# A change to a kernel

A Trainium2 kernel in raw Bass. Each change is traced through the code before it is run; then its result is given, and at the end why.

## The inputs

From the reference program:

~~~python
D_MODEL = 1024
BATCH = 1
SEQ = 512
DEPTH = 1
EPS = 1e-6
CONV_WIDTH = D_MODEL
CONV_K = 3
GDN_HEADS = 8
GDN_DK = 128
GDN_DV = 128
GDN_CONV_K = 4
GDN_CHUNK = 64
GDN_QK = GDN_HEADS * GDN_DK
GDN_VW = GDN_HEADS * GDN_DV
D_FF = 256 * ((8 * D_MODEL // 3 + 255) // 256)
FFN_CONV_K = 3
IN_SPLITS = (CONV_WIDTH, CONV_WIDTH, CONV_WIDTH, GDN_QK, GDN_QK, GDN_VW, GDN_VW, GDN_HEADS, GDN_HEADS, D_MODEL, D_MODEL)
IN_WIDTH = sum(IN_SPLITS)
CHUNK = 64
HEAD_DIM = 64
POOL_WINDOWS = (2, 4, 8, 16)
POOL_WIDTH = D_MODEL // 4
POOL_GROUP = POOL_WIDTH // len(POOL_WINDOWS)
DSA_WIDTH = 3 * D_MODEL // 8
DSA_HEADS = DSA_WIDTH // HEAD_DIM
FOX_WIDTH = 3 * D_MODEL // 8
FOX_HEADS = FOX_WIDTH // HEAD_DIM
MIX_WIDTH = POOL_WIDTH + DSA_WIDTH + FOX_WIDTH
IDX_HEADS = 8
IDX_DIM = 32
DSA_TOPK_MAX = 256
DSA_QBLOCK = 32
FOX_QBLOCK = 128
RMS_EPS = 1e-6
IN_COLS = 2 * POOL_WIDTH + 4 * DSA_WIDTH + IDX_HEADS * IDX_DIM + IDX_DIM + IDX_HEADS + 4 * FOX_WIDTH + FOX_HEADS
def setup_inputs(seed=0):
    out = dict(first_inputs(seed))
    for name, value in second_inputs(seed + 1).items():
        if name != "x":
            out[name + "_2"] = value
    return out
def setup_inputs(seed=0):
    import zlib
    import numpy as np
    out = dict(_drawn_inputs(seed))
    spreads = {}
    factors = {'gdn_norm_g': 7.622, 'norm_ffn_g': 3.721, 'norm_g_2': 5.373, 'final_g_2': 2.808}
    for name, (base, spread) in spreads.items():
        noise = np.random.default_rng([zlib.crc32(name.encode()), seed]).standard_normal(out[name].shape)
        drawn = base * np.exp(spread * noise) if base else spread * noise
        out[name] = __import__('jax').numpy.asarray(drawn.astype(out[name].dtype))
    for name, factor in factors.items():
        out[name] = (out[name] * factor).astype(out[name].dtype)
    return out
~~~

## The kernel

This version passes the check below. Parts that the changes do not touch are left out, as marked.

~~~python
from contextlib import ExitStack
import concourse.bass as bass
from concourse import mybir
P = 128
F32 = mybir.dt.float32
F32R = mybir.dt.float32r
ALU = mybir.AluOpType
ACT = mybir.ActivationFunctionType
AX_X = mybir.AxisListType.X
ds = bass.ds
T = 512
TC = T // P
D = 1024
KD = D // P
HEADS = 8
FF = 2816
FB = FF // P
# ... lines 18 to 25 left out
YB_HI, YB_LO = 4 * KD, 5 * KD
MIX_HI, MIX_LO = 2 * KD, 3 * KD
FF_CUT = (12, 10)
# ... lines 29 to 35 left out
R_MIX_G = 0
R_CONV_A = 8
R_CONV_G = 32
R_FFN_G = 128
R_CONV_F = 136
# ... lines 41 to 44 left out
R_END = R_GDN_G + 1
PAR_DMAS = 12
N_RAW = 8
AB_COLS = 2 * HEADS
HX = 6
GROUPS = HX
IDX_HEADS = 8
TOPK = 128
FILL, TAKEN = -3.0e38, -3.3e38
B_PV, B_PG, B_DQ, B_DK, B_DV, B_DG, B_IQ = 0, 256, 512, 896, 1280, 1664, 2048
B_IK, B_IW, B_FQ, B_FK, B_FV, B_FG, B_FF = 2304, 2336, 2344, 2728, 3112, 3496, 3880
B_END = B_FF + HX
SEL_AT = [P * c * (c + 1) // 2 for c in range(TC + 1)]
THIN = B_FQ - B_IK + HX
THIN_LOW = P // 2
Z_UNITS = ([("thin", 0, 0), ("iq", 0, B_IQ), ("iq", 1, B_IQ + P)]
# ... lines 61 to 66 left out
E = 16
# ... lines 68 to 75 left out
def schedule():
    at = {}
# ... lines 78 to 105 left out
    first = [4 * Z_UNITS.index(("pv", b, B_PV + b * P)) + 5 for b in range(2)]
# ... lines 107 to 111 left out
    for slot in sorted(todo):
        for _, e in sorted(todo[slot], key=lambda x: x[0]):
# ... lines 114 to 139 left out
        self.at, self.base, self.n, self.per = self.base + self.n, self.base + self.n + i * per, 0, per
# ... lines 141 to 143 left out
def hybrid_block_kernel(nc, x, norm_mix_g, w_in, conv_a_w, gdn_conv_w, gdn_A_log, gdn_dt_bias, gdn_norm_g,
                        w_a_out, w_b_out, w_o, norm_ffn_g, w_up, ffn_conv_w, w_down, norm_final_g,
                        w_in_2, norm_g_2, pool_w_2, pool_scale_2, fox_bf_2, w_out_2, final_g_2, out):
    with ExitStack() as ctx:
        def sb(name, shape, dt=F32):
            return ctx.enter_context(nc.sbuf_tensor(name, shape, dt))
        def sem(name):
            return ctx.enter_context(nc.semaphore(name))
        S = sb("S", [P, P])
        ident = sb("ident", [P, P])
# ... lines 154 to 164 left out
        ide = sb("ide", [P, E])
        warm = sb("warm", [P, TC])
        hm = sb("hm", [P, 2])
        par = sb("par", [P, R_END])
# ... lines 169 to 173 left out
        ss = sb("ss", [P, 4, TC])
# ... lines 175 to 180 left out
        raw = sb("raw", [P, 4, KD * P])
        whi = sb("whi", [P, 2, KD * P], F32R)
        wlo = sb("wlo", [P, 2, KD * P], F32R)
# ... lines 184 to 187 left out
        kc = sb("kc", [P, T])
# ... lines 189 to 198 left out
        AT = sb("AT", [P, TC, P])
# ... lines 200 to 202 left out
        ob = sb("ob", [P, TC, P])
# ... lines 204 to 224 left out
        def slot(n):
            return act_a[:, n, :] if n < SLOTS_A else act_b[:, n - SLOTS_A, :]
        def flat(t):
            return t[:].rearrange("p c j -> p (c j)")
# ... lines 229 to 235 left out
        relu = (flat(Yb), zs[:], qc[:], kc[:])
        prob = (qc[:], kc[:], flat(Yb), zs[:])
        sg = (vc, cx)
        ot = ca
        def half_tanh(n):
            return flat(AT) if n < 3 else gate[:, 7, :]
        pTs = ([pT[:, j, :] for j in range(TC)], [flat(Ui), flat(Ti), ob[:].rearrange("p c j -> p (c j)"), pT_odd[:]])
        pvb = flat(KT)
        wins = ((flat(QT), flat(dec)), (flat(LT), flat(AT)))
        gb = ctx.enter_context(nc.psum_tensor("gb", [P, 4, T], F32))
        gd = ctx.enter_context(nc.psum_tensor("gd", [P, 4, T], F32))
# ... lines 247 to 252 left out
        xin = gate[:].rearrange("p (c a) t -> p c (a t)", c=TC)
        prow = Kt[:].rearrange("p c j -> p (c j)")
        scaled = (flat(ob), flat(Yb))
        token_row, final_row = wk[:, 0:T], wk[:, T:2 * T]
        first_row = zs[:]
        def x_bank(k):
# ... lines 259 to 266 stand in the diff
            return ap.unsqueeze(2).to_broadcast([P, TC, P])
        def over(ap):
            return ap.unsqueeze(1).to_broadcast([P, TC, P])
        def row_at(m):
            at = TC * (m * (E - 1) - m * (m - 1) // 2)
            return flat(Ti)[:, at:at + TC * (E - 1 - m)].rearrange("p (c i) -> p c i", c=TC)
# ... lines 273 to 279 left out
        def unit_bank(u):
            return gb[:, u % 4 if u < 4 else u % 2, :]
        def scores(c, i):
            at = (TC - 1) * P if c == 0 else 0
            return (gb[:, 2 + i, :] if c % 2 == 0 else gd[:, i, :])[:, at:at + (c + 1) * P]
        raw_landed = [sem(f"raw_landed{i}") for i in range(4)]
        hi_ready = sem("hi_ready")
        split_ready = sem("split_ready")
        unit_done = sem("unit_done")
        out_read = sem("out_read")
        x_landed = [sem(f"x_landed{i}") for i in range(KD // 2)]
# ... lines 291 to 295 left out
        x_turned = sem("x_turned")
        xT_ready = sem("xT_ready")
        par_turned = sem("par_turned")
        par_ready = sem("par_ready")
# ... lines 300 to 306 left out
        raw_hi = sem("raw_hi")
        raw_lo = sem("raw_lo")
        x_squared = sem("x_squared")
# ... lines 310 to 313 left out
        ab_ready = sem("ab_ready")
        ab_turned = sem("ab_turned")
        abt_ready = sem("abt_ready")
        ab_exp = sem("ab_exp")
        ab_g = sem("ab_g")
# ... lines 319 to 436 left out
        N_AB = 0
        N_B = 1
        N_C1 = N_B + 8 * HEADS
        N_C2 = N_C1 + KD
        N_D = N_C2 + 2 * KD
        N_UP = [N_D + KD, 0]
        N_DN = [N_UP[0] + 2 * FF_CUT[0], 0]
        N_UP[1] = N_DN[0] + 2 * KD
        N_DN[1] = N_UP[1] + 2 * FF_CUT[1]
# ... lines 446 to 451 stand in the diff
        R_UP = [R_D + KD, R_D + KD + FF_CUT[0] + KD]
        R_DN = [R_UP[0] + FF_CUT[0], R_UP[1] + FF_CUT[1]]
        B_COLS = (A_K, A_Q, A_GA, A_CG, A_V, A_XV, A_BG, A_Z)
        block = ctx.enter_context(nc.Block())
        @block.sync
        def _(sp):
            def load(n, i, src, k=KD):
                if not isinstance(n, int) or n >= 4:
                    sp.wait_ge(split_ready, n - 3)
                dst = raw[:, i % 4, 0:k * P].rearrange("p (k n) -> p k n", k=k)
                sp.dma_start(dst, src).then_inc(raw_landed[i % 4], 16)
            xv = x[0].rearrange("(c p) d -> p c d", p=P)
            def load_x(i):
                cols = slice(2 * P * i, 2 * P * (i + 1))
                sp.dma_start(xin[:, :, cols], xv[:, :, cols]).then_inc(x_landed[i], 16)
# ... lines 467 to 470 left out
            sp.dma_start(thin(raw[:, N_AB, :]), w_in_v[:, :, A_AB:A_AB + AB_COLS]).then_inc(raw_landed[N_AB], 16)
            for i in range(2, KD // 2):
                load_x(i)
            load(N_B, N_B, w_in_v[:, :, B_COLS[0]:B_COLS[0] + P])
# ... lines 475 to 487 left out
            for src, at, n in ((gdn_A_log, 0, 8), (gdn_dt_bias, 8, 8), (fox_bf_2, 16, 6)):
                sp.dma_start(rows8[:, at:at + n], src.to_broadcast([P, n])).then_inc(par_landed, 16)
# ... lines 490 to 501 left out
            def turned_out(h):
                sp.wait_ge(o_rows, h + 1)
                dst = o_dram[:, :].rearrange("(r j) (c b i) -> j c r b i", j=B, c=TC, i=B)
                for b in range(P // B):
                    sp.dma_start(dst[:, :, :, b, :], kc[b * B:b * B + B, :].rearrange("j (c r i) -> j c r i", c=TC, i=B)).then_inc(
# ... lines 507 to 621 left out
            for u, (what, g, c) in enumerate(Z_UNITS):
# ... lines 623 to 627 left out
                if what == "thin":
                    sp.wait_ge(split_ready, n - 3)
# ... lines 630 to 652 left out
            for i, k in enumerate(W_ORDER):
# ... lines 654 to 658 left out
                sp.wait_ge(split_ready, n - 3)
                sp.dma_start(raw[:, n % 4, :], w_out_2[0, k * P:k * P + P, :]).then_inc(raw_landed[n % 4], 16)
# ... lines 661 to 665 left out
        def _(pe):
            def unit(n, i, b, k0, rhs_hi, rhs_lo, kn=KD, first=True, last=True, parts=1, ready=None, high=None, packed=False):
                pe.wait_ge(split_ready, n + 1)
                todo = []
                for k in range(kn):
                    hi = whi[:, i % 2, k * P:k * P + P]
                    lo = wlo[:, i % 2, k * P:k * P + P]
                    a, c = slot(rhs_hi + k0 + k), slot(rhs_lo + k0 + k)
                    todo += [(hi, a), (hi, c)] if packed else [(hi, a), (lo, a), (hi, c)]
                each = len(todo) // parts
                per = len(todo) // kn
                for m, (l, r) in enumerate(todo):
                    if high and m % per == 0:
                        pe.wait_ge(high[0], high[1] + m // per + 1)
                    if ready and m % per == (per - 1 if high else 0):
                        pe.wait_ge(ready[0], ready[1] + m // per + 1)
                    ins = pe.matmul(gb[:, b, :], l, r, start=(first and m == 0), stop=(last and m == len(todo) - 1))
                    if m == len(todo) - 1:
                        ins.then_inc(unit_done, 1)
                    if (m + 1) % each == 0:
                        yield
            def whole(*a, **k):
                for _ in unit(*a, **k):
                    pass
            def norm_turn(squares, start, stop, b=0):
                for c in range(TC):
                    ins = pe.matmul(gd[:, b, c * P:c * P + P], squares[:, c * P:c * P + P], ident[:], start=(start and c == 0),
                                    stop=(stop and c == TC - 1), is_transpose=True, skip_group_check=True)
                return ins
            def norm_spread(n, factors=4, b=1):
                pe.wait_ge(xr_ready, n + 1)
                for c in range(TC):
                    ins = pe.transpose(gd[:, b, c * P:c * P + P], rr[:, factors, c:c + 1].to_broadcast([P, P]), ident[:])
                ins.then_inc(norm_turned, 1)
            pe.wait_ge(masks_ready, 1)
            def turn_gains():
                pe.wait_ge(mix_landed, 16)
                pe.transpose(gd[:, 1, 0:KD], prow[0:KD, 0:P], ident[0:KD, 0:KD]).then_inc(par_turned, 1)
            def turn_x(k):
                if k % 2 == 0:
                    pe.wait_ge(x_landed[k // 2], 16)
                if k >= 5:
                    pe.wait_ge(raw_lo, k - 4)
                for c in range(TC):
                    ins = pe.transpose(x_bank(k)[:, c * P:c * P + P], xin[:, c, k * P:k * P + P], ident[:])
                ins.then_inc(x_turned, 1)
            def thin_products(k):
# ... lines 713 to 724 stand in the diff
            turn_gains()
            for k in range(1, 6):
                turn_x(k)
            thin_products(0)
            thin_products(1)
# ... lines 730 to 752 stand in the diff
                for c in range(TC):
                    ins = pe.transpose(gd[:, 1, c * P:c * P + P], sm[:, 5, c:c + 1].to_broadcast([P, P]), ident[:])
                ins.then_inc(gcum_done, 1)
            def key_products(h):
                pe.wait_ge(conv_silu, 3 * h + 1)
                for c in range(TC):
                    ins = pe.matmul(gd[:, 3, c * P:c * P + P], KT[:, c, :], KT[:, c, :], start=True, stop=True)
# ... lines 760 to 766 left out
            def step(g, h):
# ... lines 768 to 814 left out
                elif 19 <= g <= 29:
# ... lines 816 to 831 left out
                    else:
# ... lines 833 to 840 left out
                        pe.matmul(gd[:, 1, 0:P], AT[:, c, :], vn[:], start=True, stop=True).then_inc(av_done, 1)
            def head(h, peeled):
                for s in range(8):
                    if peeled and s == 0:
# ... lines 845 to 849 left out
                    elif not peeled:
                        free, count = ((conv_done, 3 * h), (cg_ready, h), (ya_ready, h), (z_ready, h))[s]
                        pe.wait_ge(free, count)
                    elif s == 3:
                        pe.wait_ge(ab_ready, 1)
                    if s == 6:
                        pe.wait_ge(lts_ready, h + 1)
                    if peeled:
                        u = unit(N_B + 8 * h + s, N_B + s, s % 4, 0, YB_HI, YB_LO, parts=4)
                    else:
                        u = unit(N_B + 8 * h + s, N_B + s, s % 4, 0, H_HI, H_LO, parts=4,
# ... lines 861 to 866 stand in the diff
                            pe.matmul(gd[:, 0, P:P + HEADS * TC], ones[:], sm[:, 0, 0:HEADS * TC],
                                      start=True, stop=True).then_inc(gcum_done, 1)
                        if s >= 3:
                            g = (s - 3) * 4 + m
                            step(g - 1 if peeled and g < 19 else g, h)
                        elif not peeled:
                            step(20 + s * 4 + m, h - 1)
                        if peeled and (s, m) == (2, 1):
                            decay_products()
                        if (s, m) == ((2, 2) if peeled else (2, 1)):
                            key_products(h)
                        if (s, m) == ((5, 0) if peeled else (4, 3)):
# ... lines 879 to 881 left out
                    for _ in u:
                        pass
# ... lines 884 to 886 left out
            for j in range(KD):
# ... lines 888 to 891 left out
                u = unit(N_C1 + j, N_C1 + j, j % 4, 0, YA_HI, YA_LO, parts=4, ready=(ya_lo, 0) if j == 0 else None)
                for m in range(4):
                    next(u)
                    if j < 3:
                        step(20 + j * 4 + m, HEADS - 1)
                for _ in u:
                    pass
            with pe.Fori(0, KD // 2) as i:
                for q in range(2):
# ... lines 901 to 903 left out
                    whole(N_C2 + 4 * i + 2 * q + 1, N_C2 + 2 * q + 1, 2 * q + 1, 0, YB_HI, YB_LO)
# ... lines 905 to 907 left out
            def down(f, i, crossed=False):
                kh = FF_CUT[f] // 2
                for m, (q, s) in enumerate(DOWN_CROSSED if crossed else DOWN):
# ... lines 911 to 916 left out
                    whole(N_DN[f] + 4 * i + m, N_DN[f] + m, q,
                          s * kh, FF_HI, FF_LO, kn=kh, first=(s == 0), last=(s == 1),
                          ready=(up_lo, f * FF_CUT[0] + kh) if q == 0 and s == 1 else None)
            def ups(f, i, opening):
                for q in range(2):
                    for s in range(2):
# ... lines 923 to 928 left out
                        first = opening and q == s == 0
                        u = unit(N_UP[f] + 4 * i + 2 * q + s, N_UP[f] + 2 * q + s, 2 * q + s, 0, H_HI, H_LO, parts=4,
                                 ready=(h_ready, KD) if first else None, high=(hn_hi, KD) if first else None)
# ... lines 932 to 959 left out
            def beside(e):
# ... lines 961 to 979 left out
                elif what == "four":
                    _, n, c, h = e
# ... lines 982 to 996 left out
                elif what == "s":
                    _, c, t = e
                    g, i = t // 2, t % 2
                    first, second = score_groups(t)
# ... lines 1001 to 1016 left out
                elif what == "t":
                    _, c, t = e
# ... lines 1019 to 1039 left out
                elif what == "pool":
# ... lines 1041 to 1044 left out
                    pe.matmul(gb[:, 2 + b, :], pw[:, b, :], wins[b][0], start=True, stop=True).then_inc(pool_done, 1)
            for u in range(len(Z_UNITS)):
                if u >= 4:
                    pe.wait_ge(z_read, u - 1 if u >= 6 else u - 3)
                p = unit(N_Z + u, N_Z + u, u % 4 if u < 4 else u % 2, 0, H_HI, H_LO, parts=4,
                         ready=(h_ready, 2 * KD) if u == 0 else None, high=(hn_hi, 2 * KD) if u == 0 else None,
# ... lines 1051 to 1072 left out
            def products(i, c):
                n, k = N_W + i, W_ORDER[i]
                hi = act_a[:, MIX_HI + k, c * P:c * P + P]
                lo = act_a[:, MIX_LO + k, c * P:c * P + P]
# ... lines 1077 to 1087 left out
            pe.wait_ge(split_ready, N_W + 1)
# ... lines 1089 to 1091 left out
            pe.wait_ge(split_ready, N_W + 2)
# ... lines 1093 to 1097 left out
            for i in range(2):
                products(i, 0)
                products(i, 1).then_inc(unit_done, 1)
            for i in range(2, KD - 2):
                pe.wait_ge(split_ready, N_W + i + 1)
# ... lines 1103 to 1105 left out
                ins.then_inc(unit_done, 1)
            pe.wait_ge(split_ready, N_W + KD - 1)
# ... lines 1108 to 1110 left out
            pe.wait_ge(split_ready, N_W + KD)
# ... lines 1112 to 1118 left out
        def _(sc):
            def split(n, i, k=KD):
                sc.wait_ge(raw_landed[i % 4], (n + 4 - i % 4) * 4)
                if not isinstance(n, int) or n >= 2:
                    sc.wait_ge(unit_done, n - 1)
                if isinstance(n, int) and n == N_Z:
                    sc.activation(thin_part(whi[:, i % 2, :], 0), thin_part(raw[:, i % 4, :], 0), ACT.Copy).then_inc(hi_ready, 1)
                else:
# ... lines 1127 to 1158 stand in the diff
                              scale=par[:, R_MIX_G + k:R_MIX_G + k + 1]).then_inc(hn_hi, 1)
            def output(h, s):
                if isinstance(h, int) and h == 0 and s < N_RAW:
                    sc.wait_ge(out_scaled, s + 1)
                else:
                    sc.wait_ge(unit_done, N_B + 8 * h + s + 1)
            def decay_exps():
# ... lines 1166 to 1175 left out
            def query_squares(h):
                sc.wait_ge(conv_silu, 3 * h + 2)
                if not (isinstance(h, int) and h == 0):
                    sc.wait_ge(o_rows, h)
                sc.activation(ob[:], QT[:], ACT.Square).then_inc(sq_ready, 1)
            def scale_rows(h):
                sc.wait_ge(lp_ready, h + 1)
                for c in range(TC):
                    ins = sc.activation(LT[:, c, :], LT[:, c, :], ACT.Copy, scale=rr[:, R_B2, c:c + 1])
                ins.then_inc(lts_ready, 1)
            def values_in(h):
                sc.wait_ge(v_put, 80 * h + 80)
                sc.wait_ge(klen_ready, h + 1)
                for c in range(TC):
                    ins = sc.activation(Vt[:, c, :], Vt[:, c, :], ACT.Copy, scale=rr[:, R_KLEN, c:c + 1])
                    if c in (0, TC - 1):
                        ins.then_inc(vtok_ready, 1)
            def step(g, h):
# ... lines 1194 to 1200 left out
                elif 19 <= g <= 29:
                    c = (g - 18) // 3
                    what = (g - 18) % 3
                    if what == 0:
                        sc.wait_ge(rhs_ready, 3 * h + c)
                        sc.activation(ob[:, c, :], gd[:, 0, P:2 * P], ACT.Copy, scale=hc[:, C_E + c:C_E + c + 1]).then_inc(qs_ready, 1)
                    elif what == 1:
                        sc.wait_ge(vn_done, 4 * h + c + 1)
                        if c < TC - 1:
                            sc.activation(vd[:], gd[:, 3, 0:P], ACT.Copy,
                                          scale=rr[:, R_BKD, c:c + 1]).then_inc(vd_ready, 1)
                        sc.activation(vn[:], gd[:, 3, 0:P], ACT.Copy, scale=rr[:, R_B2, c:c + 1]).then_inc(vn_ready, 1)
                elif g == 30:
                    sc.wait_ge(o_ready, 4 * h + 4)
                    sc.activation(osq_t, flat(ob), ACT.Square).then_inc(osq_ready, 1)
# ... lines 1216 to 1219 left out
            def first_tap(h, s):
# ... lines 1221 to 1224 left out
                sc.activation(dst[:], gb[:, s % 4, :], ACT.Copy, scale=hw[:, 4 * b + 3:4 * b + 4]).then_inc(tap_first, 1)
            def gate_in(h):
                output(h, 2)
                sc.activation(gate[:, ds(h, 1), :].rearrange("p a t -> p (a t)"), gb[:, 2, :], ACT.Tanh,
                              scale=0.5).then_inc(ga_ready, 1)
            def cg_in(h):
# ... lines 1231 to 1233 left out
                sc.activation(cx[:], gb[:, 3, :], ACT.Copy).then_inc(cg_copied, 1)
            def z_in(h):
                sc.wait_ge(unit_done, N_B + 8 * h + 8)
# ... lines 1237 to 1239 left out
                sc.activation(zs[:], gb[:, 3, :], ACT.Silu).then_inc(z_ready, 1)
# ... lines 1241 to 1255 left out
            def filter_first():
                sc.wait_ge(cg_ready, 1)
                sc.activation(ca[:], cx[:], ACT.Copy, scale=hw[:, 14:15]).then_inc(ca_first, 1)
            def level(g):
# ... lines 1260 to 1274 left out
                elif g == 17:
                    sc.wait_ge(z_done, 3)
                    z = gd[rows(0, 2), 2, 0:2 * P].rearrange("p (c i) -> p c i", c=TC)
                    sc.activation(Ui[rows(0, 2), :, rows(2, 2)], z, ACT.Copy, scale=-1.0).then_inc(u_ready, 1)
# ... lines 1279 to 1366 left out
            with sc.Fori(0, KD // 2) as i:
                for q in range(2):
                    sc.wait_ge(unit_done, N_C2 + 4 * i + 2 * q + 1)
                    sc.activation((qc, kc)[q][:], gb[:, 2 * q, :], ACT.Tanh, scale=0.5).then_inc(gb_tanh, 1)
                    split(N_C2 + 4 * i + 2 * q + 2, N_C2 + 2 * q + 2)
                    sc.wait_ge(mix_ready, 2 * i + q + 1)
                    sc.activation(act_a[:, ds(2 * i + (MIX_HI + q), 1), :].rearrange("p a t -> p (a t)"), (qc, kc)[q][:],
                                  ACT.Copy, scale=0.5).then_inc(mix_hi, 1)
                    split(N_C2 + 4 * i + 2 * q + 3, N_C2 + 2 * q + 3)
            for j in range(KD):
# ... lines 1377 to 1379 left out
                sc.activation(act_a[:, H_HI + j, :], xT[:, j, :], ACT.Copy,
                              scale=par[:, R_FFN_G + j:R_FFN_G + j + 1]).then_inc(hn_hi, 1)
# ... lines 1382 to 1387 left out
            for f in range(2):
                def up_turn(i, last=False):
                    for q in range(2):
                        for s in range(2):
# ... lines 1392 to 1395 left out
                            sc.activation(dst[:], scaled[s], ACT.Copy,
                                          scale=par[:, ds(2 * i + (R_CONV_F + 2 * 2 * FB + s * FB + f * FF_CUT[0] + q), 1)]
# ... lines 1398 to 1415 left out
                else:
                    for j in range(KD):
# ... lines 1418 to 1420 left out
                        sc.activation(act_a[:, H_HI + j, :], xT[:, j, :], ACT.Copy,
                                      scale=par[:, R_G2 + j:R_G2 + j + 1]).then_inc(hn_hi, 1)
# ... lines 1423 to 1428 left out
            def z_out(u):
                what, g, _ = Z_UNITS[u]
                if what == "v":
                    sc.wait_ge(unit_done, N_Z + u + 1)
# ... lines 1433 to 1445 left out
            def beside(e):
# ... lines 1447 to 1461 left out
                elif what == "log_f":
                    sc.wait_ge(iw_split, 1)
                    sc.activation(sm[:, 3, 0:HX * TC], sm[:, 2, 0:HX * TC], ACT.Exp, scale=-1.0).then_inc(f_exp, 1)
                elif what == "turn_f":
                    sc.wait_ge(f_turned, 1)
                    sc.activation(frow[:], gd[0:HX, 2, :], ACT.Copy, scale=-1.0).then_inc(f_rows, 1)
                elif what == "four":
                    _, n, c, h = e
# ... lines 1470 to 1480 left out
                elif what == "exp":
                    _, c, t = e
# ... lines 1483 to 1492 left out
                elif what == "weigh":
                    _, c, t = e
# ... lines 1495 to 1498 left out
                    sc.activation(p, p, ACT.Copy, scale=small[:, 24 + k:25 + k]).then_inc(p_ready, 1)
                elif what == "t":
                    _, c, t = e
# ... lines 1502 to 1534 left out
            for c in range(TC):
# ... lines 1536 to 1539 left out
                src = gb[:, 2 * c:2 * c + 2, :] if c < 2 else gd[:, 2 * c - 4:2 * c - 2, :]
# ... lines 1541 to 1546 left out
                              accum_out=small[:, 19 + half:20 + half]).then_inc(osq, 1)
            sc.wait_ge(orr, TC)
            sc.wait_ge(outs_ready, TC)
            sc.activation(outs[:, TC - 1, 0:T], outs[:, TC - 1, 0:T], ACT.Copy,
                          scale=small[:, 36 + TC - 1:36 + TC]).then_inc(outs_ready, 1)
        @block.vector
        def _(dve):
# ... lines 1554 to 1563 stand in the diff
                                      thin_part(whi[:, i % 2, :], 0).bitcast(F32), ALU.subtract).then_inc(split_ready, 1)
                else:
                    dve.tensor_tensor(wlo[:, i % 2, 0:k * P], raw[:, i % 4, 0:k * P],
                                      whi[:, i % 2, 0:k * P].bitcast(F32), ALU.subtract).then_inc(split_ready, 1)
            def log1p(e, s, t, out_):
                link(dve.tensor_scalar(s, e, 2.0, None, ALU.add))
                link(dve.reciprocal(s, s))
# ... lines 1571 to 1580 left out
            dve.tensor_reduce(ide[:], ident[:].rearrange("p (b e) -> p e b", e=E), AX_X, ALU.add)
            link(dve.tensor_reduce(sixteenths, ident[:].rearrange("p (b e) -> p b e", e=E), AX_X, ALU.add))
            dve.tensor_reduce(hm[:], sixteenths.rearrange("p (b i) -> p i b", i=2), AX_X, ALU.add)
            def sum_positions(b=0):
                link(dve.tensor_reduce(ss[:, b // 2, :], bank(gd[:, b, :]), AX_X, ALU.add))
            def mean_square():
                return dve.tensor_scalar(rr[:, 0, :], ss[:, 0, :], 1.0 / D, EPS, ALU.mult, ALU.add)
            def raw_low(k):
                dve.wait_ge(raw_hi, k + 1)
                dve.scalar_tensor_tensor(slot(YB_LO + k), x_bank(k), par[:, R_MIX_G + k:R_MIX_G + k + 1],
                                         slot(YB_HI + k).bitcast(F32), ALU.mult, ALU.subtract).then_inc(raw_lo, 1)
            def token_squares(c):
                junk = (cx, ca, vc, qc)[c][:]
                return dve.tensor_tensor_reduce(junk, xin[:, c, 0:T], xin[:, c, 0:T], 1.0, 0.0, ALU.mult, ALU.add,
                                                ss[:, 0, c:c + 1])
# ... lines 1596 to 1624 stand in the diff
            link(dve.tensor_tensor(abt, bank(gd[:, 0, :])[:, :, 0:AB_COLS],
                                   rr[:, 4, :].unsqueeze(2).to_broadcast([P, TC, AB_COLS]), ALU.mult))
            hct = lambda ap: ap.rearrange("p (h c) -> p h c", c=TC)
            link(dve.tensor_tensor(hct(sm[:, 1, 0:32]), abt[:, :, 0:HEADS].rearrange("p c h -> p h c"),
                                   rows8[:, HEADS:2 * HEADS].unsqueeze(2).to_broadcast([P, HEADS, TC]), ALU.add))
            link(dve.tensor_copy(hct(sm[:, 2, 32:64]), abt[:, :, HEADS:2 * HEADS].rearrange("p c h -> p h c")))
            link(dve.tensor_scalar(sm[:, 2, 0:32], sm[:, 1, 0:32], -1.0, None, ALU.mult))
# ... lines 1632 to 1638 left out
            dve.scalar_tensor_tensor(hct(sm[:, 0, 0:32]), hct(sm[:, 1, 0:32]), -1.0,
                                     sm[:, 4, 0:HEADS].unsqueeze(2).to_broadcast([P, HEADS, TC]),
                                     ALU.mult, ALU.mult).then_inc(ab_g, 1)
            def norm_gains():
                link(dve.tensor_tensor(par[:, R_G2:R_G2 + KD], par[:, R_G2:R_G2 + KD], par[:, R_FIN_G:R_FIN_G + KD], ALU.mult))
                dve.tensor_scalar(par[:, R_G2:R_G2 + KD], par[:, R_G2:R_G2 + KD], float(D) ** 0.5, None, ALU.mult)
                dve.tensor_scalar(par[:, R_GDN_G:R_GDN_G + 1], par[:, R_GDN_G:R_GDN_G + 1], float(P) ** 0.5, None, ALU.mult)
            for b in range(3):
                dve.tensor_copy(htaps[:, :, 4 * b:4 * b + 4],
                                par[:, R_CONV_G:R_CONV_G + 96].rearrange("p (k b h) -> p h b k", k=4, b=3)[:, :, b, :])
            link(dve.tensor_copy(htaps[:, :, 12:15],
                                 par[:, R_CONV_A:R_CONV_A + 24].rearrange("p (k h) -> p h k", k=3)))
            def decay_sums():
# ... lines 1652 to 1654 left out
                dve.tensor_tensor(sm[:, 7, 0:32], gd[:, 0, P:P + 32], sm[:, 5, 0:32], ALU.subtract).then_inc(gcum_sb, 1)
            def decay_columns():
                dve.wait_ge(cols_exp, 1)
                cols = lambda at: hcols[:, :, at:at + TC]
# ... lines 1659 to 1701 left out
            def query_rows(h):
                dve.wait_ge(kk_done, 2 * h + 2)
                dve.tensor_tensor(AT[:], bank(gd[:, 3, :]), dec[:], ALU.mult).then_inc(lt_ready, 1)
# ... lines 1705 to 1716 left out
            def query_total(h):
                dve.wait_ge(q_put, 80 * h + 80)
                dve.tensor_reduce(ss[:, 1, :], q_sums.rearrange("p (b c) -> p c b", c=TC), AX_X, ALU.add).then_inc(ss_ready, 1)
# ... lines 1720 to 1726 left out
            def step(g, h):
# ... lines 1728 to 1737 left out
                elif g == 13:
                    dve.wait_ge(z_done, 3 * h + 1)
                    z = gd[:, 2, 0:P].rearrange("p (c i) -> p c i", c=TC)
                    dve.tensor_tensor(Up[:, :, E:B], Up[:, :, E:B], z[:, :, 0:E], ALU.subtract).then_inc(u_ready, 1)
# ... lines 1742 to 1763 left out
                elif 19 <= g <= 29:
# ... lines 1765 to 1772 left out
                    elif what == 2:
                        if c == 0:
                            dve.wait_ge(av_done, 4 * h + c + 1)
                            dve.tensor_copy(ob[:, 0, :], gd[:, 1, 0:P]).then_inc(o_ready, 1)
                        else:
# ... lines 1778 to 1783 left out
                            dve.tensor_tensor(ob[:, c, :], gd[:, 1, 0:P], ob[:, c, :], ALU.add).then_inc(o_ready, 1)
                elif g == 30:
                    dve.wait_ge(osq_ready, h + 1)
                    dve.tensor_reduce(ss[:, 2, :], bank(osq_t), AX_X, ALU.add).then_inc(oss_ready, 1)
                elif g == 31:
                    dve.wait_ge(or_ready, h + 1)
                    link(dve.tensor_tensor(ob[:], ob[:], wide(rr[:, 5, :]), ALU.mult))
                    dve.wait_ge(conv_silu, min(3 * h + 4, 3 * HEADS) if isinstance(h, int) else 3 * h + 4)
                    dve.transpose(kc[:], flat(ob)).then_inc(o_rows, 1)
# ... lines 1793 to 1800 left out
            def yb_low(h):
                dve.wait_ge(yb_hi, h + 1)
                dve.tensor_tensor(act_b[:, ds(h + (YB_LO - SLOTS_A), 1), :].rearrange("p a t -> p (a t)"), yb,
                                  act_b[:, ds(h + (YB_HI - SLOTS_A), 1), :].rearrange("p a t -> p (a t)").bitcast(F32),
                                  ALU.subtract).then_inc(yb_lo, 1)
# ... lines 1806 to 1812 left out
            def conv(h, i):
                dve.wait_ge(tap_first, 3 * h + i + 1)
                dst, b, at = ((kc, 1, 0), (qc, 0, 1), (vc, 2, 0))[i]
# ... lines 1816 to 1821 left out
            def rescale(u):
                dve.wait_ge(row_kept, 1)
                dve.wait_ge(unit_done, N_B + u + 1)
                dve.tensor_tensor(gb[:, u % 4, :], gb[:, u % 4, :], first_row, ALU.mult).then_inc(out_scaled, 1)
                dve.wait_ge(out_scaled, u + 1)
            def norm_low(k):
                dve.wait_ge(hn_hi, k + 1)
                dve.scalar_tensor_tensor(act_a[:, H_LO + k, :], scaled_x(k), par[:, R_MIX_G + k:R_MIX_G + k + 1],
                                         act_a[:, H_HI + k, :].bitcast(F32), ALU.mult, ALU.subtract).then_inc(h_ready, 1)
            def xv_gate(h):
                dve.wait_ge(unit_done, N_B + 8 * h + 6)
                dve.wait_ge(cg_copied, h + 1)
                dve.tensor_tensor(cx[:], gb[:, 1, :], cx[:], ALU.mult).then_inc(cg_ready, 1)
# ... lines 1835 to 1839 left out
            def bg_in(h):
                dve.wait_ge(unit_done, N_B + 8 * h + 7)
                dve.tensor_tensor(ca[:], ca[:], gb[:, 2, :], ALU.mult).then_inc(ya_ready, 1)
            def ya_low(h):
                dve.wait_ge(ya_hi, h + 1)
                dve.tensor_tensor(act_a[:, ds(h + YA_LO, 1), :].rearrange("p a t -> p (a t)"), ca[:],
                                  act_a[:, ds(h + YA_HI, 1), :].rearrange("p a t -> p (a t)").bitcast(F32),
                                  ALU.subtract).then_inc(ya_lo, 1)
# ... lines 1848 to 1958 left out
            for j in range(KD):
# ... lines 1960 to 1971 left out
                dve.wait_ge(unit_done, N_C1 + j + 1)
# ... lines 1973 to 1976 left out
            with dve.Fori(0, KD // 2) as i:
                for q in range(2):
                    split(N_C2 + 4 * i + 2 * q + 2, N_C2 + 2 * q + 2)
                    m = (qc, kc)[q]
                    dve.wait_ge(unit_done, N_C2 + 4 * i + 2 * q + 2)
                    dve.wait_ge(gb_tanh, 2 * i + q + 1)
                    dve.scalar_tensor_tensor(m[:], m[:], 1.0, gb[:, 2 * q + 1, :], ALU.add, ALU.mult).then_inc(out_read, 1)
# ... lines 1984 to 1987 left out
                    dve.scalar_tensor_tensor(act_a[:, ds(2 * i + (MIX_LO + q), 1), :].rearrange("p a t -> p (a t)"), m[:], 0.5,
                                             act_a[:, ds(2 * i + (MIX_HI + q), 1), :].rearrange("p a t -> p (a t)").bitcast(F32),
                                             ALU.mult, ALU.subtract).then_inc(mix_lo, 1)
                    split(N_C2 + 4 * i + 2 * q + 3, N_C2 + 2 * q + 3)
            for j in range(KD):
                dve.wait_ge(unit_done, N_D + j + 1)
                dve.tensor_tensor(xT[:, j, :], xT[:, j, :], gb[:, j % 4, :], ALU.add).then_inc(out_read, 1)
# ... lines 1995 to 1997 left out
                dve.scalar_tensor_tensor(act_a[:, H_LO + j, :], xT[:, j, :], par[:, R_FFN_G + j:R_FFN_G + j + 1],
                                         act_a[:, H_HI + j, :].bitcast(F32), ALU.mult, ALU.subtract).then_inc(h_ready, 1)
# ... lines 2000 to 2004 left out
            for f in range(2):
                def up_turn(i, last=False):
                    for q in range(2):
                        for s in range(2):
                            j = 2 * i + (f * FF_CUT[0] + q)
                            dst = ((qc, kc), (vc, cx))[q][s]
                            dve.wait_ge(unit_done, N_UP[f] + 4 * i + 2 * q + s + 1)
                            dve.tensor_tensor(scaled[s], gb[:, 2 * q + s, :], flat(Vt), ALU.mult).then_inc(up_scaled, 1)
                            split(N_UP[f] + 4 * i + 2 * q + s + 2, N_UP[f] + 2 * q + s + 2)
                            dve.wait_ge(up_first, 2 * j + s + 1)
                            for a in range(1, 3):
                                at = R_CONV_F + (2 - a) * 2 * FB + s * FB + f * FF_CUT[0] + q
# ... lines 2017 to 2022 left out
                            if s == 1:
# ... lines 2024 to 2030 left out
                                dve.tensor_tensor(act_b[:, ds(2 * i + (FF_LO - SLOTS_A + q), 1), :].rearrange("p a t -> p (a t)"), g[:],
                                                  act_a[:, ds(2 * i + (FF_HI + q), 1), :].rearrange("p a t -> p (a t)").bitcast(F32),
                                                  ALU.subtract).then_inc(up_lo, 1)
# ... lines 2034 to 2040 left out
                def down(i, q, last=False, crossed=False):
# ... lines 2042 to 2046 left out
                    dve.wait_ge(unit_done, N_DN[f] + 4 * i + 2 * q + (3 if crossed and q == 0 else 2))
                    xj = xT[:, ds(2 * i + q, 1), :].rearrange("p a t -> p (a t)")
                    dve.tensor_tensor(xj, xj, gb[:, q, :], ALU.add).then_inc(out_read, 1)
# ... lines 2050 to 2057 left out
                else:
                    for j in range(KD):
                        down(j // 2, j % 2, last=j == KD - 1, crossed=j < 2)
                        dve.wait_ge(hn_hi, 2 * KD + j + 1)
                        dve.scalar_tensor_tensor(act_a[:, H_LO + j, :], xT[:, j, :], par[:, R_G2 + j:R_G2 + j + 1],
                                                 act_a[:, H_HI + j, :].bitcast(F32),
                                                 ALU.mult, ALU.subtract).then_inc(h_ready, 1)
# ... lines 2065 to 2070 left out
            dve.scalar_tensor_tensor(rr[:, 1, :], rr[:, 0, :], EPS * D, ss[:, 1, :], ALU.mult, ALU.add).then_inc(xss_ready, 1)
            def beside(e):
                what = e[0]
                if what == "turn_iw":
# ... lines 2075 to 2079 left out
                    iw_at, ff_at, scale = B_IW - B_IK, THIN - HX, float(IDX_HEADS) ** -0.5
# ... lines 2081 to 2107 left out
                elif what == "score":
                    _, n, c, h = e
# ... lines 2110 to 2122 left out
                elif what == "round":
                    _, r, c = e
# ... lines 2125 to 2129 left out
                elif what == "s":
                    _, c, t = e
# ... lines 2132 to 2147 left out
                elif what == "weigh":
                    _, c, t = e
# ... lines 2150 to 2171 left out
            def low(i, k):
                dve.wait_ge(m_hi, i + 1)
                dve.tensor_tensor(act_a[:, MIX_LO + k, :], ot[:], act_a[:, MIX_HI + k, :].bitcast(F32),
                                  ALU.subtract).then_inc(m_lo, 1)
            def z_out(u):
                what, g, _ = Z_UNITS[u]
# ... lines 2178 to 2180 left out
                dve.wait_ge(unit_done, N_Z + u + 1)
# ... lines 2182 to 2187 left out
                def scale(dst, rows=slice(0, P), factor=1.0):
# ... lines 2189 to 2267 left out
            for c in range(TC - 1):
                dve.wait_ge(orr, c + 1)
                src = gb[:, 2 * c:2 * c + 2, :] if c < 2 else gd[:, 2 * c - 4:2 * c - 2, :]
# ... lines 2271 to 2278 left out
        def _(pool):
# ... lines 2280 to 2284 left out
            link(pool.memset(ident[:], 0.0))
            pool.affine_select(out=ident[:], in_=ident[:], pattern=[[-1, P]], compare_op=ALU.not_equal, fill=1.0,
# ... lines 2287 to 2296 left out
            link(pool.memset(mhalf[:], -0.5))
            keep(triu[:], ones[:], [[1, P]], 0, -1)
            keep(negT[:], negT[:], [[1, P]], 0, -1, fill=NEG)
            def model_norm(norm):
                pool.wait_ge(xss_ready, norm + 1)
                pool.tensor_tensor(rr[:, 4, :], rr[:, 0, :], mhalf[:], ALU.pow).then_inc(xr_ready, 1)
            link(pool.tensor_tensor(rr[:, 4, :], eps_one[:], mhalf[:], ALU.pow))
# ... lines 2304 to 2310 stand in the diff
                scale_x(k)
            def head_a(h):
                pool.wait_ge(b2_ready, h + 1)
                pool.tensor_tensor(rr[:, R_BKD, :], hc[:, C_BKD:C_BKD + TC], rr[:, 1, :], ALU.mult)
                link(pool.tensor_tensor(rr[:, 2, :], rr[:, 0, :], mhalf[:], ALU.pow))
                pool.tensor_tensor(rr[:, R_KLEN, :], rr[:, 0, :], rr[:, 2, :], ALU.mult).then_inc(klen_ready, 1)
                pool.wait_ge(klen_ready, h + 1)
                for m in range(E - 1):
# ... lines 2319 to 2323 left out
                    pool.tensor_tensor(Ue[:, :, m + 1:E], Ue[:, :, m + 1:E], elt[:, :, 0:n],
                                       ALU.subtract).then_inc(el_done, 1)
                    pool.wait_ge(el_done, (E - 1) * h + m + 1)
                if isinstance(h, int) and h == 0:
# ... lines 2328 to 2330 left out
            def head_b(h):
                pool.wait_ge(ss_ready, h + 1)
                link(pool.tensor_tensor(rr[:, 6, :], ss[:, 1, :], eps_one[:], ALU.add))
                link(pool.tensor_tensor(rr[:, 6, :], rr[:, 6, :], eps_head[:], ALU.mult))
                pool.wait_ge(oss_ready, h + 1)
                link(pool.tensor_tensor(rr[:, 5, :], ss[:, 2, :], rr[:, 6, :], ALU.add))
# ... lines 2337 to 2396 left out
            pool.wait_ge(split_ready, POOL_SPLITS[0])
            for n in range(N_Z + 9, N_W):
                pool.wait_ge(hi_ready, n + 1)
                if n in POOL_SPLITS:
                    pool.tensor_tensor(wlo[:, n % 2, :], raw[:, n % 4, :], whi[:, n % 2, :].bitcast(F32),
                                       ALU.subtract).then_inc(split_ready, 1)
# ... lines 2403 to 2433 left out
~~~

## The check

Each version is built for the chip and then run in the instruction-level simulator with its race detector on. The run must end, and the outputs must be finite and agree with the reference within bounds. A version can fail by a data race, a semaphore race, a deadlock, NaN or inf, wrong values, a read of memory that it has not written, or a refusal by the build. The simulator fills memory that was never written with NaN and refuses most reads of bytes that still belong to an earlier tile.

## Change 1, to the kernel above

~~~diff
--- before.py
+++ after.py
@@ -259,8 +259,8 @@
             return (gd[:, 2, :], gd[:, 3, :], gd[:, 0, :], gb[:, 1, :], gb[:, 2, :])[k % 5]
         def scaled_x(k):
             return gate[:, k, :] if k else flat(Vt)
-        def thin(t):
-            return t.rearrange("p (k n) -> p k n", k=KD)[:, :, 0:AB_COLS]
+        def thin(t, at=0, n=AB_COLS):
+            return t.rearrange("p (k n) -> p k n", k=KD)[:, :, at:at + n]
         def thin_part(t, at):
             return t.rearrange("p (k n) -> p k n", k=KD)[:, :, at:at + THIN]
         def wide(ap):
@@ -446,6 +446,7 @@
         N_Z = N_DN[1] + 2 * KD
         N_W = N_Z + len(Z_UNITS)
         POOL_SPLITS = range(N_Z + 9, N_Z + 22)
+        POOL_EARLY = N_B + 2
         plan = schedule()
         R_C2 = KD
         R_D = R_C2 + KD
@@ -713,12 +714,9 @@
                 if k == 0:
                     pe.wait_ge(split_ready, 1)
                 pe.wait_ge(raw_lo, k + 1)
-                hi = whi[:, N_AB, k * P:k * P + AB_COLS]
-                lo = wlo[:, N_AB, k * P:k * P + AB_COLS]
-                a, c = slot(YB_HI + k), slot(YB_LO + k)
-                pe.matmul(gb[0:AB_COLS, 3, :], hi, a, start=(k == 0), stop=False)
-                pe.matmul(gb[0:AB_COLS, 3, :], lo, a, start=False, stop=False)
-                ins = pe.matmul(gb[0:AB_COLS, 3, :], hi, c, start=False, stop=(k == KD - 1))
+                both = whi[:, N_AB, k * P:k * P + 2 * AB_COLS]
+                pe.matmul(gb[0:2 * AB_COLS, 3, :], both, slot(YB_HI + k), start=(k == 0), stop=False)
+                ins = pe.matmul(gb[0:2 * AB_COLS, 3, :], both, slot(YB_LO + k), start=False, stop=(k == KD - 1))
                 if k == KD - 1:
                     ins.then_inc(unit_done, 1)
             turn_x(0)
@@ -730,23 +728,27 @@
             turn_x(6)
             thin_products(2)
             turn_x(7)
-            for k in range(3, KD):
+            thin_products(3)
+            first = unit(N_B, N_B, 0, 0, YB_HI, YB_LO, parts=KD, ready=(raw_lo, 0))
+            for k in range(4):
+                next(first)
+            for k in range(4, KD):
                 thin_products(k)
+            next(first)
             pe.wait_ge(par_landed, 16 * PAR_DMAS)
             for r in range((R_END + P - 1) // P):
                 m = min(P, R_END - r * P)
                 ins = pe.transpose(gd[:, 1, r * P:r * P + m], prow[0:m, r * P:r * P + P], ident[0:m, 0:m])
             ins.then_inc(par_turned, 1)
-            for m, _ in enumerate(unit(N_B, N_B, 0, 0, YB_HI, YB_LO, parts=4)):
-                if m == 0:
-                    pe.wait_ge(ab_ready, 1)
-                    for c in range(TC):
-                        ins = pe.transpose(gd[:, 0, c * P:c * P + AB_COLS], ob[0:AB_COLS, c, :],
-                                           ident[0:AB_COLS, 0:AB_COLS])
-                    ins.then_inc(ab_turned, 1)
-                elif m == 2:
-                    pe.wait_ge(par_ready, 2)
-                    norm_spread(0)
+            next(first)
+            next(first)
+            pe.wait_ge(ab_ready, 1)
+            for c in range(TC):
+                ins = pe.matmul(gd[:, 0, c * P:c * P + AB_COLS], ob[0:2 * AB_COLS, c, :], ide[0:2 * AB_COLS, :],
+                                start=True, stop=True)
+            ins.then_inc(ab_turned, 1)
+            for _ in first:
+                pass
             def decay_products():
                 pe.wait_ge(gcum_sb, 1)
                 pe.transpose(gd[0:HEADS * TC, 2, 0:P], sm[:, 5, 0:HEADS * TC], ident[:]).then_inc(gcum_done, 1)
@@ -861,6 +863,9 @@
                                  ready=(h_ready, 0) if s == 0 else None)
                     for m in range(4):
                         next(u)
+                        if peeled and (s, m) == (1, 0):
+                            pe.wait_ge(par_ready, 2)
+                            norm_spread(0)
                         if peeled and s == 1 and m == 3:
                             pe.wait_ge(ab_g, 1)
                             pe.matmul(gd[:, 0, 0:HEADS * TC], triu[:], sm[:, 0, 0:HEADS * TC], start=True, stop=True)
@@ -1127,32 +1132,40 @@
                     sc.activation(whi[:, i % 2, 0:k * P], raw[:, i % 4, 0:k * P], ACT.Copy).then_inc(hi_ready, 1)
             def norm_square(dst, src, gain=1.0):
                 sc.activation(dst, src, ACT.Square, scale=gain).then_inc(xsq_ready, 1)
-            for k in range(KD):
+            def x_copy(k):
                 sc.wait_ge(x_turned, k + 1)
                 sc.activation(xT[:, k, :], x_bank(k), ACT.Copy).then_inc(xT_ready, 1)
+            def x_high(k):
+                sc.wait_ge(x_turned, k + 1)
+                sc.activation(slot(YB_HI + k), x_bank(k), ACT.Copy, scale=par[:, R_MIX_G + k:R_MIX_G + k + 1]).then_inc(raw_hi, 1)
+            for k in range(4):
+                x_copy(k)
                 if k == 0:
                     sc.wait_ge(par_ready, 1)
-                sc.activation(slot(YB_HI + k), x_bank(k), ACT.Copy, scale=par[:, R_MIX_G + k:R_MIX_G + k + 1]).then_inc(raw_hi, 1)
+                x_high(k)
                 if k == 1:
                     sc.wait_ge(raw_landed[N_AB], 16)
                     sc.activation(thin(whi[:, N_AB, :]), thin(raw[:, N_AB, :]), ACT.Copy).then_inc(hi_ready, 1)
             split(N_B, N_B)
+            for k in range(4, KD):
+                x_high(k)
+            for k in range(4, KD):
+                x_copy(k)
             def token_squares(c):
                 sc.activation(flat((LT, AT, dec, Vt)[c]), xin[:, c, T:2 * T], ACT.Square,
                               accum_out=ss[:, 1, c:c + 1]).then_inc(x_squared, 1)
-            token_squares(1)
-            sc.wait_ge(unit_done, 1)
-            sc.activation(flat(ob)[0:AB_COLS, :], gb[0:AB_COLS, 3, :], ACT.Copy).then_inc(ab_ready, 1)
             token_squares(2)
             token_squares(3)
+            sc.wait_ge(unit_done, 1)
+            sc.activation(flat(ob)[0:2 * AB_COLS, :], gb[0:2 * AB_COLS, 3, :], ACT.Copy).then_inc(ab_ready, 1)
             split(N_B + 1, N_B + 1)
             sc.wait_ge(abt_ready, 1)
             sc.activation(sm[:, 3, 0:32], sm[:, 2, 0:32], ACT.Exp, scale=-1.0)
             sc.activation(sm[:, 3, 32:64], sm[:, 2, 32:64], ACT.Exp, scale=-1.0)
             sc.activation(sm[:, 4, 0:HEADS], rows8[:, 0:HEADS], ACT.Exp).then_inc(ab_exp, 1)
+            split(N_B + 2, N_B + 2)
             sc.wait_ge(norm_turned, SPREAD_AT[0])
             sc.activation(first_row, gd[:, 1, :], ACT.Copy).then_inc(row_kept, 1)
-            split(N_B + 2, N_B + 2)
             def norm_hi(k):
                 sc.wait_ge(hn_ready, k + 1)
                 sc.activation(act_a[:, H_HI + k, :], scaled_x(k), ACT.Copy,
@@ -1554,10 +1567,10 @@
             own = Steps(dve, dve_order)
             link = own.link
             def split(n, i, k=KD):
-                if isinstance(n, int) and n in POOL_SPLITS:
+                if isinstance(n, int) and (n in POOL_SPLITS or n == POOL_EARLY):
                     return
                 dve.wait_ge(hi_ready, n + 1)
-                if isinstance(n, int) and n - 1 in POOL_SPLITS:
+                if isinstance(n, int) and (n - 1 in POOL_SPLITS or n - 1 == POOL_EARLY):
                     dve.wait_ge(split_ready, n)
                 if isinstance(n, int) and n == N_Z:
                     dve.tensor_tensor(thin_part(whi[:, i % 2, :], THIN_LOW), thin_part(raw[:, i % 4, :], 0),
@@ -1596,29 +1609,35 @@
             dve.wait_ge(par_turned, 1)
             dve.tensor_copy(par[:, 0:KD], gd[:, 1, 0:KD]).then_inc(par_ready, 1)
             dve.wait_ge(par_ready, 1)
+            def late_squares(c):
+                junk = (kc[:], flat(AT))[c]
+                dve.tensor_tensor_reduce(junk, xin[:, c, T:2 * T], xin[:, c, T:2 * T], 1.0, 0.0, ALU.mult, ALU.add,
+                                         ss[:, 1, c:c + 1]).then_inc(x_squared, 1)
             for k in range(KD):
+                if k == 4:
+                    split(N_B, N_B)
                 raw_low(k)
                 if k == 1:
                     dve.wait_ge(hi_ready, 1)
-                    dve.tensor_tensor(thin(wlo[:, N_AB, :]), thin(raw[:, N_AB, :]), thin(whi[:, N_AB, :]).bitcast(F32),
+                    dve.tensor_tensor(thin(whi[:, N_AB, :], AB_COLS), thin(raw[:, N_AB, :]), thin(whi[:, N_AB, :]).bitcast(F32),
                                       ALU.subtract).then_inc(split_ready, 1)
                     dve.wait_ge(x_landed[0], 16)
                     dve.wait_ge(x_landed[1], 16)
-                if 1 <= k <= 4:
+                if 1 <= k <= 2:
                     token_squares(k - 1)
-                elif k == 5:
-                    dve.wait_ge(x_landed[2], 16)
-                    dve.wait_ge(x_landed[3], 16)
-                    dve.tensor_tensor_reduce(kc[:], xin[:, 0, T:2 * T], xin[:, 0, T:2 * T], 1.0, 0.0, ALU.mult, ALU.add,
-                                             ss[:, 1, 0:1]).then_inc(x_squared, 1)
-            split(N_B, N_B)
+            dve.wait_ge(x_landed[2], 16)
+            dve.wait_ge(x_landed[3], 16)
+            token_squares(2)
+            token_squares(3)
+            for c in range(2):
+                late_squares(c)
             dve.wait_ge(x_squared, TC)
             link(dve.tensor_tensor(ss[:, 0, :], ss[:, 0, :], ss[:, 1, :], ALU.add))
             mean_square().then_inc(xss_ready, 1)
+            split(N_B + 1, N_B + 1)
             dve.wait_ge(par_turned, 2)
             dve.tensor_copy(par[:, KD:R_END], gd[:, 1, KD:R_END]).then_inc(par_ready, 1)
             dve.wait_ge(par_ready, 2)
-            split(N_B + 1, N_B + 1)
             dve.wait_ge(ab_turned, 1)
             dve.wait_ge(xr_ready, 1)
             abt = sm[:, 9, 0:AB_COLS * TC].rearrange("p (c h) -> p c h", h=AB_COLS)
@@ -2304,7 +2323,11 @@
             model_norm(0)
             pool.wait_ge(row_kept, 1)
             pool.wait_ge(xT_ready, KD)
-            pool.wait_ge(split_ready, N_B + 3)
+            pool.wait_ge(split_ready, POOL_EARLY)
+            pool.wait_ge(hi_ready, POOL_EARLY + 1)
+            pool.tensor_tensor(wlo[:, POOL_EARLY % 2, :], raw[:, POOL_EARLY % 4, :],
+                               whi[:, POOL_EARLY % 2, :].bitcast(F32), ALU.subtract).then_inc(split_ready, 1)
+            pool.wait_ge(ab_g, 1)
             def scale_x(k):
                 pool.tensor_tensor(scaled_x(k), xT[:, k, :], first_row, ALU.mult).then_inc(hn_ready, 1)
             for k in range(4):
~~~

### Trace

1. Hunks in order.
- `thin` gains `at` and `n`.
- `POOL_EARLY = N_B + 2` = 3.
- `thin_products` becomes two matmuls of 32 stationary columns into `gb[0:32, 3]`.
- PE start: unit N_B is cut into 8 parts, four of them between thin products. The `ab` transposes become matmuls against `ide`.
- `norm_spread(0)` moves into `head` at (1, 0).
- ACT: for k=4..7 all `x_high` come before all `x_copy`. `token_squares(1)` goes, and `split(N_B + 2)` moves ahead of `row_kept`.
- DVE: split 3 is skipped, split(N_B) moves to k=4, `late_squares` writes `kc` and `AT`, and the thin low part goes into `whi`.
- Pool does split 3 and waits on `ab_g`.

2. Are the thin values right? Per k, `whi[:, 0, k*128 : k*128+32]` holds hi in columns 0..15 and lo in 16..31. The DVE write `thin(whi[:, N_AB, :], AB_COLS)` covers columns 16..31, shape [128, 8, 16], and PE waits `split_ready` 1. PSUM rows 0..15 get hi·a + hi·c, and rows 16..31 get lo·a + lo·c. `ide` reduces `ident` over b of "p (b e)", so `ide[p, e]` is 1 where p % 16 = e. `ob[0:32, c, :]`ᵀ @ `ide[0:32, :]` is [128, 16] and adds rows j and j+16. The result is the old sum plus the tiny lo·c term.

3. Are those operands legal and written? Both are F32, start at partition 0 and have K=32; M=128, N=16, output in one bank. ACT now copies `gb[0:32, 3, :]` into 32 rows of `ob`, the same rows PE wrote. `ide` is written by DVE before every `raw_low`, and PE has passed `raw_lo` 8. Four groups with `start=True` share bank gd0, but each is one matmul in its own columns, so cleared bits harm nothing.

4. Does unit N_B run? `todo` has 24 entries; parts=8 gives each=3 and per=3. At m=0 it waits `raw_lo` 1, at m=9 `raw_lo` 4, at m=21 `raw_lo` 8. The first `next` waits `split_ready` 2, from DVE at k=4 before `raw_low(4)`. That needs `hi_ready` 2, from ACT after `x_high(3)`, which needs `x_turned` 4. PE has issued turns 0..7 and thin 0..3 by then, needing at most `raw_lo` 4. No cycle. The thin group uses gb3 and the unit gb0. `unit_done` becomes 1 at thin k=7, then 2 at the unit's last matmul, which is issued later.

5. Are the x banks reused too early? Turn 5 waits `raw_lo` 1, turn 6 waits 2, turn 7 waits 3; for k=0..3 ACT still copies before `x_high`, so the copy is covered. Banks of k=4..7 are gb2, gd2, gd3, gd0, now read late by `x_copy`. gd0 is next written after `ab_ready`, which ACT raises after all copies. gb2 is next written by unit N_B+2 behind `split_ready` 4, which follows `hi_ready` 4. gd2 and gd3 are used later still, in `head`. No write meets a late copy.

6. Do ACT and DVE meet in one bank? `x_copy(4)` reads gb2, and `raw_low(4)` reads gb2 after `raw_hi` 5; nothing orders the pair, and k=5..7 are alike. The Trainium skill's PSUM page says two reads by different engines in one bank and quadrant still collide. In time, ACT has `x_high` 4 to 7 (four passes of 512) before the copies, while DVE has split N_B (1024 elements) and then lows 4 to 7. Both start near the end of ACT's split. Low 4 spans about 1.1 to 1.8 µs and copy 4 starts about 2.6; low 7 ends about 3.8 and copy 7 starts about 4.5. Typical timing keeps them apart, though a slower DVE would not. The bytes are only read, so there is no data hazard, but this stays the open risk.

7. Squares. ACT gives `ss[:, 1, 2:4]` with two increments and `late_squares` gives columns 0 and 1 with two; the wait is for the full 4. DVE's `token_squares` come before `late_squares` on the FIFO queue. DVE waits `x_landed` 2 and 3 before the late halves. ACT's reads follow `x_turned` 8. `kc` and `AT` are junk here, and their later writers come after DVE's further steps. `gate` overwrites `xin` only after `row_kept`, downstream of `xss_ready`.

8. Split 2 and 3. ACT split 2 overwrites `whi[:, 0]` after `unit_done` 1, so thin is finished. ACT split 3 waits `raw_landed[3]` 16 and `unit_done` 2, so `whi[:, 1]` and `wlo[:, 1]` are free. Pool waits `split_ready` 3 and `hi_ready` 4, writes `wlo[:, 1]` and raises to 4. DVE's split 4 has `n - 1 == POOL_EARLY` and waits 4, so increments stay ordered. Load 7 of raw slot 3 waits `split_ready` 4, now Pool's read. The operands are SBUF, legal for Pool.

9. Can the moved waits lock? Pool needs `row_kept`; ACT needs `norm_turned`, given by PE at (1, 0). That PE point needs `split_ready` 3 (DVE, right after `xss_ready`), `par_ready` 2 and `xr_ready` 1. DVE's par copy needs `par_turned` 2, issued before. `abt_ready` needs `ab_turned`, which PE issues before the unit's end. ACT split 3 needs `unit_done` 2, also before. PE at (1, 3) waits `ab_g`, from DVE after `ab_exp`, which ACT gives before split 3. PE at (2, 0) waits `split_ready` 4, reached by Pool after `row_kept`. Every link points backwards.

10. gd1: `norm_spread(0)` overwrites it after `par_ready` 2, the DVE read. ACT's `row_kept` read must precede the next PE write. PE's unit N_B+2 passes `split_ready` 4 only after Pool saw `row_kept`, so the moved ACT copy is still covered. `ab_g` only delays Pool; DVE raises it before its rescales.

11. Weighing: values, counters and buffer lifetimes close. The riskiest new access is `x_copy(4..7)` reading banks that `raw_low` also reads; against writers it closes by `ab_ready` and `split_ready` 4, and against the DVE reads only by timing. Should the check count unordered reads of one bank, a bank conflict would come first. The forecast is a pass, with that reservation.

Verdict before the run: it passes the check (chance of passing: 69 in 100).

### Result

The version failed with a data race.

~~~text
PsumBankConflict: PSUM bank conflict (core 0): Activation READ(gb) and the earlier DVE READ(gb) both use PSUM bank 2, partitions 0-31, and nothing orders them: the earlier instruction is DVE instruction #16 and engine Activation is only synchronized with DVE instructions through #11.
Prior Instruction I-5948 : DVE TensorScalarPtr wait:S[raw_hi]>=5 out=[dt.float32r@act_b_set+6144:[[8192, 128], [1, 512]]] in=[dt.float32@gb_set+1024:[[2048, 128], [1, 512]], dt.float32@par_set+4:[[287, 128], [1, 1]], dt.float32@act_b_set+2048:[[8192, 128], [1, 512]]] op0=AluOpType.mult reverse0=False op1=AluOpType.subtract reverse1=False apply_transpose=False is_tensor_scalar_addr=False is_scalar_tensor_tensor=True is_tensor_tensor_scan=False negate_second_output=False  update:S[raw_lo]++1
Current Instruction I-4408 : ACT Activation wait:S[x_turned]>=5 out=[dt.float32@xT_set+2048:[[4096, 128], [1, 512]]] in=[dt.float32@gb_set+1024:[[2048, 128], [1, 512]], 0, 1, 0] func=ActivationFunctionType.Copy  update:S[xT_ready]++1
~~~

## Trying a fix

Step 6 found this fault: `x_copy(4)` on Activation reads gb bank 2 while `raw_low(4)`, the DVE instruction #16 of the message, has read it with only `raw_hi` >= 5 as its order. Pairs 5 to 7 share the slip in gd. Each copy must wait for its own `raw_lo` count, which keeps the highs first.

~~~diff
--- before.py
+++ after.py
@@ -1151,4 +1151,5 @@
                 x_high(k)
             for k in range(4, KD):
+                sc.wait_ge(raw_lo, k + 1)
                 x_copy(k)
             def token_squares(c):
~~~

Each late copy now follows `raw_low(k)`, so all four banks have ordered readers. The lows need only `raw_hi` up to 8 and `hi_ready` 2, both raised by ACT before the first copy, so no cycle forms. Later `raw_lo` increments follow the counted ones on DVE. Writers of those banks remain behind `ab_ready` or `split_ready` 4. The remaining risk is a second unordered access among the moved squares or the Pool split, perhaps in left-out lines. Chance of passing: 85 in 100.

The patched version passed the check.

The run confirms that all late copies are ordered well enough for the check; it was not run on a chip. The patch cures the fault and keeps the highs first. It gives up the freedom of a copy to start before its own low. The forecast's "The lows need only `raw_hi` up to 8 and `hi_ready` 2" leaves out DVE's waits for `par_turned` 1 and for `x_landed[0]` and `x_landed[1]` at 16; neither waits for a late copy.

## Why change 1 failed

The deciding rule is that two engines may not touch one PSUM bank and quadrant unordered, reads included. The Trainium skill's PSUM page states it, and measured such colliding reads as an error with mostly wrong data, so a chip would be harmed whenever the two overlap in time. Before the change, ACT copied each bank ahead of the `raw_hi` increment that released DVE's read.

The trace in hindsight. Step 6 said that "nothing orders the pair" and cited the collision rule, then set the finding aside on estimated times. A check for unordered accesses asks for a semaphore path, and the only wait in `x_copy` was `sc.wait_ge(x_turned, k + 1)`, a PE count. Even in time, the estimate gave under a microsecond of spacing, which orders nothing. The patched version supplies the missing path.

The words "there is no data hazard" in step 6 are also false: the PSUM page says that colliding readers mostly get wrong data.

Step 11 repeated the error by making the verdict hang on whether the check counts two reads. The rule that step 6 had cited already counts them.

Step 5 asked only about writers reusing the banks. Its remark that for k = 0 to 3 "the copy is covered" names the old protection, which the new loops drop for k = 4 to 7.

To carry over. When a change reorders one engine's accesses to a PSUM bank around the increment that releases another engine's access to the same bank and quadrant, look for a semaphore path between the two accesses, reads included. An estimated gap in time does not order them.
